# A change to a kernel

A Trainium2 kernel in Tile. Each change is traced through the code before it is run; then its result is given, and at the end why.

## The inputs

From the reference program:

~~~python
D_MODEL = 1024
BATCH = 1
SEQ = 512
DEPTH = 1
GRID_W = 64
CTX_LEN = 256
N_HEADS = 4
D_KEY = D_MODEL // 2
D_VAL = D_MODEL
HEAD_K = D_KEY // N_HEADS
HEAD_V = D_VAL // N_HEADS
DECAY_RANK = 16
DECAY_TAU = 16.0
CHUNK = 64
D_CONV = D_MODEL
CONV_W = 3
D_FF = ((-(-8 * D_MODEL // 3)) + 255) // 256 * 256
EPS = 1e-6
IN_SPLITS = (D_KEY, D_KEY, D_VAL, D_VAL, 2 * DECAY_RANK, D_CONV, D_CONV, D_CONV, D_MODEL, D_MODEL)
N_IN = sum(IN_SPLITS)
kernel_name = "hybrid_gla_shortconv_dit_block"
_drawn_inputs = setup_inputs
def setup_inputs(seed: int = 0) -> dict:
    key = jax.random.key(seed)
    ks = jax.random.split(key, 20)
    nrm = lambda k, shape, s: jax.random.normal(k, shape, jnp.float32) * s
    return {
        "x": nrm(ks[0], (BATCH, SEQ, D_MODEL), 1.0),
        "c": nrm(ks[1], (BATCH, D_MODEL), 1.0),
        "ctx": nrm(ks[2], (BATCH, CTX_LEN, D_MODEL), 1.0),
        "c_ctx": nrm(ks[3], (D_MODEL,), 1.0),
        "w_ada": nrm(ks[4], (DEPTH, D_MODEL, 6 * D_MODEL), 0.5 * D_MODEL ** -0.5),
        "b_ada": nrm(ks[5], (DEPTH, 6 * D_MODEL), 0.01),
        "g_mix": 1.0 + nrm(ks[6], (DEPTH, D_MODEL), 0.02),
        "w_in": nrm(ks[7], (DEPTH, D_MODEL, N_IN), D_MODEL ** -0.5),
        "w_dec_up": nrm(ks[8], (DEPTH, 2, DECAY_RANK, D_KEY), DECAY_RANK ** -0.5),
        "b_dec": nrm(ks[9], (DEPTH, 2, D_KEY), 0.1),
        "g_head": 1.0 + nrm(ks[10], (DEPTH, HEAD_V), 0.02),
        "w_gla_out": nrm(ks[11], (DEPTH, D_VAL, D_MODEL), D_VAL ** -0.5),
        "w_conv": nrm(ks[12], (DEPTH, CONV_W, D_CONV), CONV_W ** -0.5),
        "w_conv_out": nrm(ks[13], (DEPTH, D_CONV, D_MODEL), D_CONV ** -0.5),
        "w_mix_out": nrm(ks[14], (DEPTH, D_MODEL, D_MODEL), D_MODEL ** -0.5),
        "g_ffn": 1.0 + nrm(ks[15], (DEPTH, D_MODEL), 0.02),
        "w_ffn_in": nrm(ks[16], (DEPTH, D_MODEL, 2 * D_FF), D_MODEL ** -0.5),
        "w_ffn_out": nrm(ks[17], (DEPTH, D_FF, D_MODEL), D_FF ** -0.5),
        "g_final": 1.0 + nrm(ks[18], (D_MODEL,), 0.02),
    }
def setup_inputs(seed=0):
    import zlib
    import numpy as np
    out = dict(_drawn_inputs(seed))
    spreads = {}
    factors = {'ctx': 14.554,
     'c_ctx': 22.611,
     'b_ada': 4.45,
     'g_mix': 6.622,
     'w_dec_up': 3.214,
     'b_dec': 64.0,
     'g_head': 176.717,
     'g_ffn': 64.0,
     'g_final': 23.818}
    for name, (base, spread) in spreads.items():
        noise = np.random.default_rng([zlib.crc32(name.encode()), seed]).standard_normal(out[name].shape)
        drawn = base * np.exp(spread * noise) if base else spread * noise
        out[name] = __import__('jax').numpy.asarray(drawn.astype(out[name].dtype))
    for name, factor in factors.items():
        out[name] = (out[name] * factor).astype(out[name].dtype)
    return out
~~~

## The kernel

This version passes the check below. Parts that the changes do not touch are left out, as marked.

~~~python
from contextlib import ExitStack
import concourse.bass as bass
import concourse.tile as tile
from concourse import mybir
from concourse._compat import with_exitstack
from concourse.masks import make_identity
F32 = mybir.dt.float32
F32R = mybir.dt.float32r
BF16 = mybir.dt.bfloat16
U8 = mybir.dt.uint8
AF = mybir.ActivationFunctionType
ALU = mybir.AluOpType
PSUM = bass.MemoryType.PSUM
P = 128
D = 1024
KT = D // P
T = 512
TC = 256
NT = T // P
NC_ = TC // P
H = 4
HV = 256
CH = 64
DFF = 2816
FT = DFF // P
EPS = 1e-6
INV_TAU = 1.0 / 16.0
QSCALE = 128.0 ** -0.5
ORDER0 = "17 B 3 B 4 B 6 B 9 B 1 F0 5 B 1 kt0 1 A 4 F1 kv0 4 kt1 1 A 1 A 2 kv1 3 A 3 o 8 A 13 ot"
ORDER = "10 B 1 B 2 B 6 B 9 B 4 B F0 17 kt0 F1 A 2 kv0 2 kt1 11 kv1 A A 1 A A 2 o 33 ot"
ORDER3 = "3 B 4 B 3 B 12 B 4 B B 9 F1 F0 11 kt0 5 kv0 2 kt1 11 kv1 13 o 10 ot"
CQ, CK, CV, CG, CD = 0, 512, 1024, 2048, 3072
CCB, CCC, CCH, CGA, CGB = 3104, 4128, 5152, 6176, 7200
R_GM, R_GF, R_BA, R_GH, R_BD, R_WC, R_N = 0, 8, 16, 64, 66, 74, 98
@with_exitstack
def hybrid_block(ctx: ExitStack, tc: tile.TileContext, x, c, ctxt, c_ctx, w_ada, b_ada, g_mix, w_in,
                 w_dec_up, b_dec, g_head, w_gla_out, w_conv, w_conv_out, w_mix_out, g_ffn,
                 w_ffn_in, w_ffn_out, g_final, out):
    nc = tc.nc
    x, ctxt, out = x[0], ctxt[0], out[0]
    w_ada, w_in, w_gla_out, w_conv_out, w_mix_out = (w[0] for w in (w_ada, w_in, w_gla_out, w_conv_out, w_mix_out))
    w_ffn_in, w_ffn_out = w_ffn_in[0], w_ffn_out[0]
    cst = ctx.enter_context(tc.tile_pool(name="cst", bufs=1))
    wp = ctx.enter_context(tc.tile_pool(name="wp", bufs=3))
    up = ctx.enter_context(tc.tile_pool(name="up", bufs=1))
    sm = ctx.enter_context(tc.tile_pool(name="sm", bufs=4))
    ps = ctx.enter_context(tc.tile_pool(name="ps", bufs=8, space=PSUM))
    NU = 10
    NX = 29
    G3 = 4
    def u2(name, dt=F32, shape=(P, 512)):
        return up.tile(list(shape), dt, tag="u2", name=name, bufs=NU)
    def uv(name, dt=F32, shape=(P, 512)):
        return up.tile(list(shape), dt, tag="uv", name=name, bufs=6)
    def hbig(name):
        t = [up.tile([P, 4, T], F32R, tag="hb", name=f"{name}{i}", bufs=4) for i in range(4)]
        return t[:2], t[2:]
    def uh(name, dt=F32, shape=(P, 512)):
        return up.tile(list(shape), dt, tag="uh", name=name, bufs=8)
    def uo(name, dt=F32, shape=(P, 512)):
        return up.tile(list(shape), dt, tag="uo", name=name, bufs=8)
    def ux(name, dt=F32, shape=(P, 512)):
        return ep.tile(list(shape), dt, tag="ux", name=name, bufs=NX)
    def bank(name, shape=(P, 512)):
        return ps.tile(list(shape), F32, tag="ps", name=name, bufs=3)
    def gbank(name, shape=(P, 512)):
        return ps.tile(list(shape), F32, tag="pg", name=name, bufs=5)
    pinned = [False]
    def pin(ins):
        if pinned[0]:
            tc.keep_in_program_order(ins)
    class Pinned:
        def __init__(self, engine):
            self.engine = engine
        def __getattr__(self, op):
            return lambda *a, **k: pin(getattr(self.engine, op)(*a, **k))
    act_, dve = Pinned(nc.scalar), Pinned(nc.vector)
    def f32(ap):
        return ap.bitcast(F32)
    def split(src, hi, lo):
        act_.copy(hi, src)
        dve.tensor_sub(lo, src, f32(hi))
    def raw_unit(src, name):
        a, b = src.shape[0] // P, src.shape[1]
        r = wp.tile([P, a, b], F32, tag="raw", name=f"r_{name}", bufs=4)
        nc.sync.dma_start(r, src.rearrange("(a p) b -> p a b", p=P))
        return r
    def split_raw(r, name):
        shp = list(r.shape)
        hi = wp.tile(shp, F32R, tag="whi", name=f"h_{name}", bufs=4)
        lo = wp.tile(shp, F32R, tag="wlo", name=f"l_{name}", bufs=4)
        split(r, hi, lo)
        return hi, lo
    class Slab:
        def __init__(self, w, c0, n, name, k0=0, k1=KT):
            per = 1024 // n
            self.u = []
            for k in range(k0, k1, per):
                e = min(k + per, k1)
                hl = split_raw(raw_unit(w[k * P:e * P, c0:c0 + n], f"{name}_{k}"), f"{name}_{k}")
                self.u += [(hl, i) for i in range(e - k)]
            self.k0 = k0
        def at(self, k, cs):
            (hi, lo), i = self.u[k - self.k0]
            return hi[:, i, cs], lo[:, i, cs]
    def pe_pin(ins):
        if pinned[0]:
            tc.keep_in_program_order(ins)
    def mm(*a, **k):
        pe_pin(nc.tensor.matmul(*a, **k))
    def tr(*a):
        pe_pin(nc.tensor.transpose(*a))
    def mm3(o, a, b, start, stop):
        mm(o, a[0], b[0], start=start, stop=False)
        mm(o, a[0], b[1], start=False, stop=False)
        mm(o, a[1], b[0], start=False, stop=stop)
    def rstd_of(ss, n, width, name):
        r = sm.tile([P, n], F32, tag=f"rs{n}", name=f"rs_{name}")
        act_.activation(r, ss, AF.Sqrt, bias=eps, scale=1.0 / width)
        dve.reciprocal(r, r)
        return r
    hp = tc.alloc_tile_pool(name="hp", bufs=1)
    def token_load(i):
        if i < NT:
            xt = hp.tile([P, D], F32, tag="xt", name=f"xt{i}", bufs=4)
            nc.sync.dma_start(xt, x[i * P:(i + 1) * P, :])
        else:
            xt = wp.tile([P, D], F32, tag="raw", name=f"xt{i}", bufs=4)
            nc.sync.dma_start(xt, ctxt[(i - NT) * P:(i - NT + 1) * P, :])
        return xt
    c_rows = cst.tile([16, P], F32, name="c_rows")
    nc.sync.dma_start(c_rows[0:8, :], c.rearrange("o (r f) -> (o r) f", f=P))
    nc.sync.dma_start(c_rows[8:16, :], c_ctx.rearrange("(r f) -> r f", f=P))
    xts = [token_load(i) for i in range(NT)]
    ident = cst.tile([P, P], F32, name="ident")
    make_identity(nc, ident)
    vrow = u2("vrow")
    vec = cst.tile([P, R_N], F32, name="vec")
    def small_vectors(vs):
        for r0, src in vs:
            n = src.shape[1] // P
            for d in range(src.shape[0]):
                nc.sync.dma_start(vrow[r0 + d * n:r0 + (d + 1) * n, :P], src[d:d + 1, :].rearrange("o (r f) -> (o r) f", f=P))
    small_vectors(((R_GM, g_mix), (R_GF, g_ffn), (R_BA, b_ada)))
    eps = cst.tile([P, 1], F32, name="eps")
    nc.vector.memset(eps, EPS)
    ones = cst.tile([P, P], F32R, name="ones")
    smask = cst.tile([P, TC + T], BF16, name="smask")
    nc.vector.memset(smask, 1.0)
    nc.vector.memset(smask.rearrange("p (n c) -> p n c", c=CH)[:, :, 0:1], 0.0)
    zeros = cst.tile([P, T], BF16, name="zeros")
    nc.vector.memset(zeros, 0.0)
    masks = []
    for d in range(2):
        m = u2(f"m{d}")
        if d == 0:
            nc.vector.memset(m[:, P:2 * P], 1.0)
            nc.vector.tensor_copy(ones, m[:, P:2 * P])
        s = 1 if d == 0 else -1
        nc.gpsimd.memset(m, 1.0)
        nc.gpsimd.affine_select(out=m[:, :P], in_=m[:, :P], compare_op=ALU.is_ge, fill=0.0, base=0,
                                pattern=[[s, P]], channel_multiplier=-s)
        mk = cst.tile([P, NT, P], U8, name=f"mask{d}")
        for s_ in range(NT):
            nc.vector.tensor_copy(mk[:, s_, :], m[:, :P])
        masks.append(mk)
    TP = []
    for d in range(2):
        t = cst.tile([P, NT, P], F32, name=f"TP{d}")
        nc.vector.memset(t, 0.0)
        TP.append(t)
    cps = bank("cps")
    nc.tensor.transpose(cps[:, :16], c_rows, ident[:16, :16])
    c2 = cst.tile([P, 16], F32, name="c2")
    nc.scalar.activation(c2, cps[:, :16], AF.Silu)
    root = sm.tile([P, 1], F32, tag="ss", name="root")
    nc.scalar.activation(root, c2[:, 0:1], AF.Sqrt, bias=eps, scale=0.0)
    c2v = c2.rearrange("p (s k) -> p k s", s=2)
    cw = u2("cw", F32, (P, KT, 32))
    nc.vector.memset(cw, 0.0)
    nc.vector.tensor_copy(cw[:, :, 0:2], c2v)
    sel = hp.tile([P, 2], F32, name="sel")
    nc.vector.tensor_add(sel, ident[:, 0:2], ident[:, 32:34])
    for g_ in (64, 96):
        nc.vector.tensor_add(sel, sel, ident[:, g_:g_ + 2])
    xsT = hp.tile([P, KT, T], F32, name="xsT")
    def normed(i, xt):
        junk = u2(f"junk{i}", BF16, (P, D))
        ss = sm.tile([P, 1], F32, tag="ss", name=f"ss{i}")
        act_.activation(junk, xt, AF.Square, accum_out=ss)
        dve.tensor_scalar_mul(xt, xt, rstd_of(ss, 1, D, f"x{i}"))
    def turn(i, xt, dst, j):
        for hh_ in range(2):
            tp = gbank(f"xtp{i}_{hh_}", (P, 4, P))
            for k in range(4):
                tr(tp[:, k, :], xt[:, (hh_ * 4 + k) * P:(hh_ * 4 + k + 1) * P], ident)
            (act_.copy if hh_ == 0 else dve.tensor_copy)(dst[hh_][:, :, j * P:(j + 1) * P], tp)
    modT = cst.tile([P, KT, 2, 2], F32, name="modT")
    gs = cst.tile([P, KT, 2], F32, name="gs")
    def ada_load(p_):
        us = []
        src = w_ada[:, :2 * D].rearrange("(k p) (s f) -> p k s f", p=P, s=2)[:, :, :, p_ * 256:(p_ + 1) * 256]
        if p_ < 2:
            for k in range(0, KT, 2):
                if p_ == 0:
                    t = wp.tile([P, 2, 2, 256], F32, tag="raw", name=f"wa{p_}{k}", bufs=4)
                else:
                    t = hp.tile([P, 2, 2, 256], F32, tag="wa", name=f"wa{p_}{k}", bufs=4)
                for i in range(2):
                    nc.sync.dma_start(t[:, i], src[:, k + i])
                us += [t[:, i].rearrange("p s f -> p (s f)") for i in range(2)]
        else:
            for k in range(KT):
                t = (uh if p_ == 2 else uo)(f"wa{p_}{k}", F32, (P, 2, 256))
                nc.sync.dma_start(t, src[:, k])
                us.append(t.rearrange("p s f -> p (s f)"))
        return us
    def ada_rows(p_, us):
        rows = gbank(f"ada{p_}")
        for k in range(KT):
            g_ = 32 * (k % 4)
            mm(rows[g_:g_ + 32, :], cw[:, k, :], us[k], start=k < 4, stop=k >= KT - 4)
        rsb = u2(f"adar{p_}")
        dve.tensor_copy(rsb, rows)
        return rsb
    hhi, hlo = hbig("h")
    h = [(hhi[k // 4][:, k % 4, :], hlo[k // 4][:, k % 4, :]) for k in range(KT)]
    hc = []
    def mod_split(src, f, j, hi, lo):
        g_, sh = gs[:, f, j:j + 1], modT[:, f, 0, j:j + 1]
        act_.activation(hi, src, AF.Identity, scale=g_, bias=sh)
        dve.tensor_scalar(src, src, g_, sh, ALU.mult, ALU.add)
        dve.tensor_sub(lo, src, f32(hi))
    def mod_cols(p_, rsb):
        cp = gbank(f"adac{p_}")
        for i in range(4):
            mm(cp[:, 2 * i:2 * i + 2], rsb[:, i * P:(i + 1) * P], sel, start=True, stop=True)
        fs = slice(2 * p_, 2 * p_ + 2)
        ba = vec[:, R_BA:R_BA + 2 * KT].rearrange("p (s f) -> p f s", s=2)
        dve.tensor_tensor(modT[:, fs], cp[:, 0:8].rearrange("p (s f c) -> p f s c", f=2, s=2),
                          ba[:, fs, :].unsqueeze(3).broadcast_to([P, 2, 2, 2]), ALU.add)
        dve.scalar_tensor_tensor(gs[:, fs, :], modT[:, fs, 1, :], 1.0,
                                 vec[:, R_GM + 2 * p_:R_GM + 2 * p_ + 2].unsqueeze(2).broadcast_to([P, 2, 2]), ALU.add, ALU.mult)
    def modulate(f):
        mod_split(xsT[:, f, :], f, 0, *h[f])
    def wdu_load():
        wraw = u2("wraw")
        whi_ = u2("wdhi", F32R)
        for d in range(2):
            for r in range(4):
                nc.sync.dma_start(wraw[d * 64 + r * 16:d * 64 + r * 16 + 16, :], w_dec_up[0, d])
        return wraw, whi_
    def wdu_split(wraw, whi_):
        dve.tensor_copy(whi_, wraw)
        for d in range(2):
            a = d * 64
            dve.tensor_copy(wdu[a:a + 32, :], f32(whi_)[a:a + 32, :])
            dve.tensor_sub(wdu[a + 32:a + 64, :], wraw[a + 32:a + 64, :], f32(whi_)[a + 32:a + 64, :])
    wdu = cst.tile([P, 512], F32R, name="wdu")
    ddT = cst.tile([P, TC + T], F32R, name="ddT")
    def proj(slab, j, name, rhs=None, lo=0, n=T, o=None):
        o = bank(name) if o is None else o
        for _ in proj_steps(slab, j, o, rhs, lo, n):
            pass
        return o
    def proj_steps(slab, j, o, rhs=None, lo=0, n=T):
        rhs = rhs or h
        for k in range(KT):
            if k:
                yield
            mm3(o[:, lo:lo + n], slab.at(k, slice(j * P, (j + 1) * P)),
                (rhs[k][0][:, lo:lo + n], rhs[k][1][:, lo:lo + n]), k == 0, k == KT - 1)
    def run(steps):
        for _ in steps:
            pass
    pr = [dict(v=[None] * (NC_ + NT)) for _ in range(H)]
    stv = [u2(f"st{i}", F32, (P, 4, P)) for i in range(2)]
    def v_load(hd, q):
        return raw_unit(w_in[q * 512:(q + 1) * 512, CV + hd * HV:CV + (hd + 1) * HV], f"v{hd}_{q}")
    def v_split(hd, q, r):
        hi, lo = split_raw(r, f"v{hd}_{q}")
        pr[hd].setdefault("vw", []).extend((hi[:, i, :], lo[:, i, :]) for i in range(4))
    def kq_load(hd, q):
        t = wp.tile([P, 4, 256], F32, tag="raw", name=f"r_kq{hd}_{q}", bufs=4)
        nc.sync.dma_start(t[:, :, 0:P], w_in[q * 512:(q + 1) * 512, CK + hd * P:CK + (hd + 1) * P].rearrange("(a p) b -> p a b", p=P))
        nc.sync.dma_start(t[:, :, P:], w_in[q * 512:(q + 1) * 512, CQ + hd * P:CQ + (hd + 1) * P].rearrange("(a p) b -> p a b", p=P))
        return t
    def slab_split(store, key, q, r, name):
        if key not in store:
            store[key] = Slab.__new__(Slab)
            store[key].u, store[key].k0 = [], 0
        hl = split_raw(r, name)
        store[key].u += [(hl, i) for i in range(4)]
    def kq_split(hd, q, r):
        slab_split(pr[hd], "kq", q, r, f"kq{hd}_{q}")
    def v_tile(hd, i):
        units = pr[hd]["vw"]
        o = bank(f"v{hd}_{i}")
        for k in range(KT):
            yield
            a = hc[k] if i < NC_ else h[k]
            j = (i if i < NC_ else i - NC_) * P
            mm3(o[:, :HV], (a[0][:, j:j + P], a[1][:, j:j + P]), units[k], k == 0, k == KT - 1)
        v_done(hd, i, o)
    def v_done(hd, i, o):
        if i % 2 == 0:
            pr[hd]["vt", i // 2] = uv(f"v{hd}_{i // 2}", F32R, (P, 2, HV)), u2(f"vl{hd}_{i // 2}", F32R, (P, 2, HV))
        t = tuple(w_[:, i % 2, :] for w_ in pr[hd]["vt", i // 2])
        split(o[:, :HV], *t)
        pr[hd]["v"][i] = t
        if hd == 0:
            st = stv[i // 4][:, i % 4, :].rearrange("p (d m l r) -> p d m l r", d=2, m=2, l=2)
            ddr = o[:, HV:HV + 32].rearrange("p (d r) -> p d r", d=2)
            ddh = sm.tile([P, 2, 16], F32R, tag="ddh", name=f"ddh{i}", bufs=2)
            act_.copy(ddh, ddr)
            act_.copy(st[:, :, :, 0, :], f32(ddh).unsqueeze(2).broadcast_to([P, 2, 2, 16]))
            dve.tensor_tensor(st[:, :, :, 1, :], ddr.unsqueeze(2).broadcast_to([P, 2, 2, 16]),
                              f32(ddh).unsqueeze(2).broadcast_to([P, 2, 2, 16]), ALU.subtract)
    def k_tile(hd, ctx_):
        if "kT" not in pr[hd]:
            pr[hd]["kT"] = gp.tile([P, TC + T], F32, tag="kT", name=f"kT{hd}", bufs=2)
        kT = pr[hd]["kT"]
        if ctx_:
            o = bank(f"kc{hd}")
            yield
            yield from proj_steps(pr[hd]["kq"], 0, o, hc, 0, TC)
            act_.copy(kT[:, :TC], o[:, :TC])
        else:
            o = bank(f"kl{hd}")
            yield
            yield from proj_steps(pr[hd]["kq"], 0, o)
            act_.copy(kT[:, TC:], o)
    def q_tile(hd):
        o = bank(f"q{hd}")
        yield
        yield from proj_steps(pr[hd]["kq"], 1, o)
        pr[hd]["qT"] = gp.tile([P, T], F32, tag="qT", name=f"qT{hd}", bufs=2)
        dve.tensor_scalar_mul(pr[hd]["qT"], o, QSCALE)
    def ddt(a, e):
        tp = gbank(f"ddt{a}")
        for i in range(a, e):
            tr(tp[:, (i - a) * P:(i - a + 1) * P], stv[i // 4][:, i % 4, :], ident)
        dve.tensor_copy(ddT[:, a * P:e * P], tp[:, :(e - a) * P])
    NW = HV + 32
    def w0_load(p_):
        r = hp.tile([P, 2, NW + 256], F32, tag="wr", name=f"r_w0{p_}", bufs=3)
        for d0, c0, n in ((0, CV, HV), (HV, CD, 32), (NW, CK, P), (NW + P, CQ, P)):
            nc.sync.dma_start(r[:, :, d0:d0 + n], w_in[p_ * 256:(p_ + 1) * 256, c0:c0 + n].rearrange("(a p) b -> p a b", p=P))
        return r
    def w0_at(k, a, e):
        return tuple(w_[:, k % 2, a:e] for w_ in w0[k // 2])
    def gather_v(os, src, k, passes=False, base=0):
        if passes:
            for a, b in ((0, 0), (0, 1), (1, 0)):
                for i, o in enumerate(os, base):
                    mm(o[:, :NW], src[k][a][:, i * P:(i + 1) * P], w0_at(k, 0, NW)[b],
                       start=k == 0 and a + b == 0, stop=k == KT - 1 and a == 1)
            return
        for i, o in enumerate(os, base):
            mm3(o[:, :NW], tuple(w_[:, i * P:(i + 1) * P] for w_ in src[k]), w0_at(k, 0, NW), k == 0, k == KT - 1)
    def gather(o, c0, src, k, n=T):
        mm3(o[:, :n], w0_at(k, c0, c0 + P), tuple(w_[:, :n] for w_ in src[k]), k == 0, k == KT - 1)
    w0 = []
    def warm(n):
        for _ in range(n):
            mm(vo[0], zeros[:, :P], zeros, start=True, stop=True)
    vo = [bank(f"v0_{NC_}")]
    was, wrs = [], []
    for p_ in range(4):
        if p_:
            wrs.append(w0_load(p_))
        was.append(ada_load(p_))
        if p_ == 0:
            wrs.append(w0_load(p_))
        if p_ == 1:
            xcs = [token_load(NT + i) for i in range(NC_)]
    small_vectors(((R_GH, g_head), (R_BD, b_dec[0]), (R_WC, w_conv[0])))
    wdu_ = wdu_load()
    lat = (xsT[:, :4, :], xsT[:, 4:, :])
    pinned[0] = True
    normed(0, xts[0])
    for i in range(NT):
        if i + 1 < NT:
            normed(i + 1, xts[i + 1])
        turn(i, xts[i], lat, i)
    vps = bank("vps")
    tr(vps[:, :64], vrow[:64, :P], ident[:64, :64])
    dve.tensor_copy(vec[:, :64], vps[:, :64])
    rsb = ada_rows(0, was[0])
    warm(4)
    mod_cols(0, rsb)
    warm(6)
    def w0_split(p_):
        w0.append(split_raw(wrs[p_], f"w0{p_}"))
    def mod_lo(f):
        g_, sh = gs[:, f, 0:1], modT[:, f, 0, 0:1]
        src = xsT[:, f, :]
        dve.tensor_scalar(src, src, g_, sh, ALU.mult, ALU.add)
        dve.tensor_sub(h[f][1], src, f32(h[f][0]))
    w0.append(tuple(wp.tile([P, 2, NW + 256], F32R, tag=t, name=f"{t}_w00", bufs=4) for t in ("whi", "wlo")))
    act_.copy(w0[0][0], wrs[0])
    act_.activation(h[0][0], xsT[:, 0, :], AF.Identity, scale=gs[:, 0, 0:1], bias=modT[:, 0, 0, 0:1])
    dve.tensor_sub(w0[0][1], wrs[0], f32(w0[0][0]))
    mod_lo(0)
    modulate(1)
    vo += [(bank if i < 3 else gbank)(f"v0_{NC_ + i}") for i in range(1, NT)]
    ko, qo = gbank("kl0"), gbank("q0")
    def mod_ctx(f):
        t = uh(f"hc{f}", F32R, (P, 2, TC))
        mod_split(xcT[f // 4][:, f % 4, :], f, 1, t[:, 0, :], t[:, 1, :])
        hc.append((t[:, 0, :], t[:, 1, :]))
    def gather_kq(k):
        gather(ko, NW, h, k)
        gather(qo, NW + P, h, k)
    for k in range(KT):
        p_ = k // 2 + 1
        more = k % 2 == 1 and p_ < 4
        if more:
            w0_split(p_)
            gather_v(vo[:2], h, k)
            rsb = ada_rows(p_, was[p_])
            gather_kq(k - 1)
            mod_cols(p_, rsb)
            modulate(2 * p_)
            modulate(2 * p_ + 1)
            gather_v(vo[2:], h, k, base=2)
            if p_ > 1:
                for f in range(2 * p_ - 4 if p_ == 2 else 2 * p_ - 2, 2 * p_):
                    mod_ctx(f)
        else:
            gather_v(vo, h, k, passes=k == 0)
        if k % 2 or k >= 6:
            gather_kq(k)
        if k == 1:
            for i in range(NC_):
                normed(NT + i, xcs[i])
        if k == 2:
            xcT = [wp.tile([P, 4, TC], F32, tag="raw", name=f"xcT{i}", bufs=4) for i in range(2)]
            for i in range(NC_):
                turn(NT + i, xcs[i], xcT, i)
        if k == 6:
            for f in (6, 7):
                mod_ctx(f)
    hp.release()
    gp = tc.alloc_tile_pool(name="gp", bufs=1)
    og = []
    kT0 = pr[0]["kT"] = gp.tile([P, TC + T], F32, tag="kT", name="kT0", bufs=2)
    act_.copy(kT0[:, TC:], ko)
    pr[0]["qT"] = gp.tile([P, T], F32, tag="qT", name="qT0", bufs=2)
    dve.tensor_scalar_mul(pr[0]["qT"], qo, QSCALE)
    vc = [gbank(f"v0_{i}") for i in range(NC_)]
    kc = gbank("kc0")
    for i in range(NT):
        v_done(0, NC_ + i, vo[i])
    def head0_gather():
        for k in range(KT + 2):
            if k < KT:
                gather_v(vc, hc, k)
            if k >= 2:
                gather(kc, NW, hc, k - 2, TC)
            if k == 1:
                wdu_split(*wdu_)
            if k == KT - 1:
                ddt(NC_, NC_ + NT)
                vps2 = gbank("vps2")
                tr(vps2[:, :R_N], vrow[:R_N, :P], ident[:R_N, :R_N])
                dve.tensor_copy(vec[:, 64:], vps2[:, 64:R_N])
    def head0_ctx():
        for i in range(NC_):
            v_done(0, i, vc[i])
        act_.copy(kT0[:, :TC], kc[:, :TC])
    def g3(name, bufs):
        return gp.tile([P, TC + T], F32, tag="g3", name=name, bufs=bufs)
    NCH, NLC, NS = (TC + T) // CH, T // CH, (TC + T) // P
    orders = [list(range(NS)), [1, 0] + list(range(NS - 1, NC_ - 1, -1))]
    def decays(hd):
        t1s, las, bs = [], [], []
        for d in range(2):
            bd = vec[:, R_BD + d * H + hd:R_BD + d * H + hd + 1]
            t1, la = g3(f"t1_{hd}{d}", G3), g3(f"la_{hd}{d}", G3)
            for (o0, n_) in ((0, TC), (TC, T)):
                z = gbank(f"z{hd}{d}{o0}")
                mm(z[:, :n_], wdu[d * 64:(d + 1) * 64, hd * P:(hd + 1) * P], ddT[d * 64:(d + 1) * 64, o0:o0 + n_],
                                 start=True, stop=True)
                act_.activation(t1[:, o0:o0 + n_], z[:, :n_], AF.Abs, bias=bd)
                dve.tensor_scalar(la[:, o0:o0 + n_], z[:, :n_], bd, 0.0, ALU.add, ALU.min)
            t1s.append(t1)
            las.append(la)
            yield
        for d in range(2):
            act_.activation(t1s[d], t1s[d], AF.Exp, scale=-1.0)
        yield
        for d in range(2):
            act_.activation(t1s[d], t1s[d], AF.Ln, bias=1.0)
            dve.tensor_sub(las[d], t1s[d], las[d])
            b = g3(f"b_{hd}{d}", G3)
            if d == 0:
                dve.tensor_tensor_scan(b, smask, las[d], 0.0, ALU.mult, ALU.add)
            else:
                dve.tensor_tensor_scan(b[:, ::-1], smask, las[d][:, ::-1], 0.0, ALU.mult, ALU.add)
            bs.append(b)
            if d == 0:
                yield
        pr[hd]["b"] = bs
    def scaled(hd):
        kT, qT = pr[hd]["kT"], pr[hd]["qT"]
        pr[hd].update(parts=[], k2s=[None, None], q2s=[None, None], decs=[None, None], kts=[None, None], states=[{}, {}])
        def first(d):
            bc = pr[hd]["b"][d].rearrange("p (n c) -> p n c", c=CH)
            mid, last = (CH // 2 - 1, CH - 1) if d == 0 else (CH // 2, 0)
            lat = bc[:, TC // CH:, :]
            X1 = gp.tile([P, NLC, CH], F32, tag="g2", name=f"X1_{hd}{d}", bufs=6)
            dve.tensor_tensor(X1, lat, lat[:, :, mid:mid + 1].broadcast_to([P, NLC, CH]), ALU.subtract)
            k2 = g3(f"k2_{hd}{d}", G3)
            dve.tensor_tensor(k2.rearrange("p (n c) -> p n c", c=CH), bc, bc[:, :, last:last + 1].broadcast_to([P, NCH, CH]), ALU.subtract)
            return bc[:, :, last], X1.rearrange("p n c -> p (n c)"), k2
        def exps1(d, X1):
            q1 = gp.tile([P, T], F32, tag="g2", name=f"q1_{hd}{d}", bufs=6)
            k1 = gp.tile([P, T], F32, tag="g2", name=f"k1_{hd}{d}", bufs=6)
            act_.activation(q1, X1, AF.Exp, scale=-INV_TAU)
            act_.activation(k1, X1, AF.Exp, scale=INV_TAU)
            return q1, k1
        def exps2(d, ends, k2):
            q2 = gp.tile([P, T], F32, tag="g2", name=f"q2_{hd}{d}", bufs=6)
            act_.activation(q2, pr[hd]["b"][d][:, TC:], AF.Exp, scale=-INV_TAU)
            act_.activation(k2, k2, AF.Exp, scale=INV_TAU)
            ed = sm.tile([P, NCH], F32, tag="ed", name=f"ed{hd}{d}")
            act_.activation(ed, ends, AF.Exp, scale=-INV_TAU)
            return q2, ed
        e0, X0, k20 = first(0)
        q10, k10 = exps1(0, X0)
        yield
        e1, X1, k21 = first(1)
        q20, ed0 = exps2(0, e0, k20)
        yield
        dve.tensor_mul(q10, q10, qT)
        dve.tensor_mul(k10, k10, kT[:, TC:])
        q11, k11 = exps1(1, X1)
        yield
        dve.tensor_mul(q20, q20, qT)
        dve.tensor_mul(k20, k20, kT)
        pr[hd]["parts"].append((q10, k10, q20, k20, ed0, 0, 1))
        q21, ed1 = exps2(1, e1, k21)
        yield
        dve.tensor_mul(q11, q11, qT)
        dve.tensor_mul(k11, k11, kT[:, TC:])
        yield
        dve.tensor_mul(q21, q21, qT)
        dve.tensor_mul(k21, k21, kT)
        pr[hd]["parts"].append((q11, k11, q21, k21, ed1, 1, 0))
    def scores(hd, d):
        q1, k1, q2, k2, ed, first_half, second_half = pr[hd]["parts"][d]
        F = gbank(f"F{hd}{d}", (P, NT, P))
        mm(F.rearrange("p s c -> p (s c)"), zeros[:, :P], zeros, start=True, stop=True)
        HC = CH // 2
# ... lines 556 to 573 left out
        dec = sm.tile([P, NS], F32, tag="dec", name=f"dec{hd}{d}")
# ... lines 575 to 578 left out
    def keys(hd, d):
        kt = gp.tile([P, NS - 1, P], F32R, tag="kt", name=f"kt{hd}{d}", bufs=2)
        parts = []
        for a, e in ((0, 2), (2, NS - 1)):
            tp = gbank(f"kt{hd}{d}{a}", (P, 4, P))
            for i in range(a, e):
                s_ = orders[d][i]
                tr(tp[:, i - a, :], pr[hd]["k2s"][d][:, s_ * P:(s_ + 1) * P], ident)
            kl = u2(f"ktl{hd}{d}{a}", F32R, (P, e - a, P))
            split(tp[:, :e - a, :], kt[:, a:e, :], kl)
            parts += [(kt[:, a + i, :], kl[:, i, :]) for i in range(e - a)]
        pr[hd]["kts"][d] = parts
    def recur(hd, d):
        v, kts, decs, states = (pr[hd][n] for n in ("v", "kts", "decs", "states"))
        S = None
        if d == 1:
            pf = gp.tile([P, T], F32, tag="g2", name=f"pf{hd}", bufs=6)
            dve.tensor_add(pf, TP[0].rearrange("p s c -> p (s c)"), TP[1].rearrange("p s c -> p (s c)"))
            pr[hd]["pf"] = [gp.tile([P, T], F32R, tag="g2", name=f"pf{i}{hd}", bufs=6) for i in "hl"]
            split(pf, *pr[hd]["pf"])
        kv = [gbank(f"kv{hd}{d}{i}", (P, 2, HV)) for i in range(3)]
        for i, s_ in enumerate(orders[d][:-1]):
            mm3(kv[i // 2][:, i % 2, :], kts[d][i], v[s_], True, True)
        for i, s_ in enumerate(orders[d][:-1]):
            Sn = gp.tile([P, HV], F32, tag="S", name=f"S{hd}{d}{s_}", bufs=9)
            if S is None:
                dve.tensor_copy(Sn, kv[i // 2][:, i % 2, :])
            else:
                dve.scalar_tensor_tensor(Sn, S, decs[d][:, s_:s_ + 1], kv[i // 2][:, i % 2, :], ALU.mult, ALU.add)
            S = Sn
            states[d][orders[d][i + 1]] = S
    def outputs(hd):
        v, q2s, states = (pr[hd][n] for n in ("v", "q2s", "states"))
        pf = pr[hd]["pf"]
        ss = sm.tile([P, NT], F32, tag="sso", name=f"sso{hd}")
        ops = []
        for s_ in range(NT):
            sl = slice(s_ * P, (s_ + 1) * P)
            if s_ % 2 == 0:
                ob = gbank(f"o{hd}{s_}", (P, 2, HV))
            o = ob[:, s_ % 2, :]
            mm3(o, tuple(w_[:, sl] for w_ in pf), v[NC_ + s_], True, False)
            for d in range(2):
                mm(o, q2s[d][:, sl], states[d][NC_ + s_], start=False, stop=d == 1)
            ops.append(o)
        for s_ in range(NT):
            junk = gp.tile([P, HV], F32, tag="junk", name=f"ju{hd}{s_}")
            act_.activation(junk, ops[s_], AF.Square, accum_out=ss[:, s_:s_ + 1])
        pr[hd]["o"] = ops, rstd_of(ss, NT, HV, f"o{hd}")
    def turned(hd):
        ops, r = pr[hd]["o"]
        ot = [gbank(f"ot{hd}{j}") for j in range(2)]
        for s_ in range(NT):
            on = gp.tile([P, HV], F32, tag="on", name=f"on{hd}{s_}", bufs=2)
            act_.mul(on, ops[s_], r[:, s_:s_ + 1])
            for j in range(2):
                tr(ot[j][:, s_ * P:(s_ + 1) * P], on[:, j * P:(j + 1) * P], ident)
        for j in range(2):
            t = uo(f"og{hd}{j}")
            dve.tensor_scalar_mul(t, ot[j], vec[:, R_GH + j:R_GH + j + 1])
            og.append(t)
    mg = [None] * KT
    slabs = {}
    def g_tile(hd, j):
        o = bank(f"g{hd}_{j}")
        yield
        yield from proj_steps(slabs["g", hd], j, o)
        t = gp.tile([P, T], F32, tag="sg", name=f"sg{hd}_{j}", bufs=3)
        if hd == 0:
            dve.tensor_copy(t, o)
            g_open.append((j, t))
            return
        for i, t_ in g_open:
            act_.activation(t_, t_, AF.Silu)
            dve.tensor_mul(og[i], og[i], t_)
        g_open.clear()
        act_.activation(t, o, AF.Silu)
        dve.tensor_mul(og[2 * hd + j], og[2 * hd + j], t)
    g_open = []
    def gb_tile(p_, j):
        o = bank(f"gb{p_}{j}")
        yield
        yield from proj_steps(slabs["gb", p_], j, o)
        mg[2 * p_ + j] = uh(f"m{p_}{j}")
        act_.activation(mg[2 * p_ + j], o, AF.Sigmoid)
    G_ORDER = [("g", 1), ("g", 2), ("gb", 0), ("gb", 1), ("gb", 2), ("g", 3), ("gb", 3)]
    queue = [("g", 0, q) for q in range(2)] + [(a, n_, q) for n_ in range(1, H) for a in ("v", "kq") for q in range(2)] + [(a, n_, q) for a, n_ in G_ORDER for q in range(2)]
    loaded = []
    def load_unit():
        if len(loaded) < len(queue):
            a, n_, q = queue[len(loaded)]
            if a == "v":
                r = v_load(n_, q)
            elif a == "kq":
                r = kq_load(n_, q)
            else:
                c0 = (CG if a == "g" else CGB) + n_ * 256
                r = raw_unit(w_in[q * 512:(q + 1) * 512, c0:c0 + 256], f"{a}{n_}_{q}")
            loaded.append(r)
    splits = [0]
    def split_unit():
        i = splits[0]
        splits[0] += 1
        a, n_, q = queue[i]
        if a == "v":
            v_split(n_, q, loaded[i])
        elif a == "kq":
            kq_split(n_, q, loaded[i])
        else:
            slab_split(slabs, (a, n_), q, loaded[i], f"{a}{n_}_{q}")
        load_unit()
    def fills(hd):
        if hd < 0:
            for j in range(2):
                yield from g_tile(0, j)
        elif hd + 1 < H:
            n_ = hd + 1
            for i in range(NC_ + NT):
                yield from v_tile(n_, i)
            for t in (k_tile(n_, True), k_tile(n_, False), q_tile(n_)):
                yield from t
        else:
            for a, p_ in G_ORDER:
                for j in range(2):
                    yield from (g_tile if a == "g" else gb_tile)(p_, j)
    for _ in range(4):
        load_unit()
    stages = {hd: dict(A=decays(hd), B=scaled(hd)) for hd in range(H)}
    head0_gather()
    split_unit()
    split_unit()
    head0_ctx()
    SPLITS0 = (5, 9)
    SPLITS = (3, 34, 60, 61)
    SPLITS1 = (25, 34, 60, 61)
    SPLITS3 = (8, 15, 24, 29, 42, 46, 48, 58, 71, 76, 79, 96)
    work, nwork = fills(-1), 0
    def fill(n, hd):
        nonlocal nwork
        for _ in range(n):
            if nwork in (SPLITS0 if hd < 0 else SPLITS1 if hd == 0 else SPLITS if hd + 1 < H else SPLITS3):
                split_unit()
            next(work, None)
            nwork += 1
    fill(4, -1)
    ddt(0, NC_)
    for _ in range(2):
        next(stages[0]["A"])
    fill(5, -1)
    next(stages[0]["A"])
    fill(8, -1)
    run(stages[0]["A"])
    for hd in range(H):
        work, nwork = fills(hd), 0
        for p_ in ((ORDER0 if hd == 0 else ORDER) if hd + 1 < H else ORDER3).split():
            if p_ == "A":
                if hd + 1 < H:
                    next(stages[hd + 1]["A"], None)
            elif p_ == "B":
                next(stages[hd]["B"], None)
            elif p_ in ("ot", "o"):
                (turned if p_ == "ot" else outputs)(hd)
            elif p_[0] in "Fk":
                dict(F=scores, kt=keys, kv=recur)[p_[:-1]](hd, int(p_[-1]))
            else:
                fill(int(p_), hd)
        if hd + 1 < H:
            run(stages[hd + 1]["A"])
            fill(73 - nwork, hd)
    fill(113 - nwork, H - 1)
    pinned[0] = False
    gp.release()
    ep = ctx.enter_context(tc.tile_pool(name="ep", bufs=1))
    mod2 = cst.tile([P, KT], F32, name="mod2")
    gates = {}
    ada_todo = [(2, q) for q in range(4)] + [(3, q) for q in range(4)] + [(4, q) for q in range(4)] + [(5, q) for q in range(4)]
    ada_open = []
    def ada_tick():
        for m, q, acc in ada_open:
            o = gbank(f"ad{m}{q}")
            if m != 3:
                for i in range(2):
                    nc.tensor.matmul(o[:, :256], ones, acc[:, i, :], start=i == 0, stop=i == 1)
                g_ = gates[m][q // 2][:, (q % 2) * 256:(q % 2 + 1) * 256]
# ... lines 763 to 773 left out
        if m != 3 and q == 0:
            gates[m] = [u2(f"gt{m}{i}") for i in range(2)]
            for i in range(2):
                nc.sync.dma_start(gates[m][i], b_ada[0, m * D + i * 512:m * D + (i + 1) * 512].partition_broadcast(P))
        acc = u2(f"acc{m}{q}", F32, (P, 256))
        for z in range(2):
            c0 = m * D + q * 256
            w_ = raw_unit(w_ada[z * 512:(z + 1) * 512, c0:c0 + 256], f"wa{m}{q}_{z}")
            for k in range(4):
                ck = c2[:, z * 4 + k:z * 4 + k + 1]
# ... lines 784 to 792 left out
    ROWS, GW = T // CH, 64
    cu = []
    for pr in range(KT // 2):
        ada_tick()
        sl_ = Slab(w_in, CCC + pr * 256, 256, f"cc{pr}")
        ccs = []
        for j in range(2):
# ... lines 800 to 803 left out
        ada_tick()
        sl_ = Slab(w_in, CCH + pr * 256, 256, f"ch{pr}")
        ucs = []
        for j in range(2):
# ... lines 808 to 817 left out
        ada_tick()
        sl_ = Slab(w_in, CCB + pr * 256, 256, f"cb{pr}")
        for j in range(2):
            o = proj(sl_, j, f"cb{pr}{j}")
# ... lines 822 to 827 left out
    def branch_gate(pr):
        sl_ = Slab(w_in, CGA + pr * 256, 256, f"ga{pr}")
        for j in range(2):
            o = proj(sl_, j, f"ga{pr}{j}")
            sas[pr, j] = ux(f"sa{pr}{j}")
            nc.scalar.activation(sas[pr, j], o, AF.Sigmoid)
# ... lines 834 to 861 left out
    for i in range(2):
        gf = uo(f"gf{i}")
        nc.sync.dma_start(gf, g_ffn[0, i * 512:(i + 1) * 512].partition_broadcast(P))
        nc.vector.scalar_tensor_tensor(gates[4][i], gates[4][i], 1.0, gf, ALU.add, ALU.mult)
    x1 = []
    for t in range(NT):
        xt = [uo(f"x1_{t}{i}") for i in range(2)]
        for i in range(2):
            nc.sync.dma_start(xt[i], x[t * P:(t + 1) * P, i * 512:(i + 1) * 512])
        x1.append(xt)
    sso = cst.tile([P, NT, 2], F32, name="ssm")
    h2h, h2l = hbig("h2")
    h2 = [(h2h[k // 4][:, k % 4, :], h2l[k // 4][:, k % 4, :]) for k in range(KT)]
    xgs = {}
    def scale2(t):
        ss = sm.tile([P, 1], F32, tag="ss", name=f"s2_{t}")
        dve.tensor_add(ss, sso[:, t, 0:1], sso[:, t, 1:2])
        r = rstd_of(ss, 1, D, f"f{t}")
        return lambda: gained2(t, r)
    def gained2(t, r):
        for q in range(2):
            xgs[t, q] = u2(f"xg{t}{q}")
            dve.scalar_tensor_tensor(xgs[t, q], x1[t][q], r, gates[4][q], ALU.mult, ALU.mult)
    tps = {}
    def turn2(t):
        for q in range(2):
            tp = tps[t, q] = (gbank if t < 2 else bank)(f"x1t{t}{q}", (P, 4, P))
            for k in range(4):
                tr(tp[:, k, :], xgs[t, q][:, k * P:(k + 1) * P], ident)
    def add2(t, q):
        tmp = tps[t, q, 0] = u2(f"h2t{t}{q}", F32, (P, 4, P))
        dve.tensor_tensor(tmp, tps[t, q], mod2[:, 4 * q:4 * q + 4].unsqueeze(2).broadcast_to([P, 4, P]), ALU.add)
    def split2(t, q):
        split(tps[t, q, 0], h2h[q][:, :, t * P:(t + 1) * P], h2l[q][:, :, t * P:(t + 1) * P])
    def shift2(t):
        for q in range(2):
            tmp = tps[t, q, 0] = u2(f"h2t{t}{q}", F32, (P, 4, P))
            for k in range(4):
                act_.activation(tmp[:, k, :], tps[t, q][:, k, :], AF.Identity, bias=mod2[:, 4 * q + k:4 * q + k + 1])
            split2(t, q)
    def residual(t, ch, o):
        tmp = u2(f"mt{ch}{t}")
        dve.tensor_mul(tmp, o, gates[2][ch])
        dve.tensor_add(x1[t][ch], x1[t][ch], tmp)
        act_.activation(tmp, x1[t][ch], AF.Square, accum_out=sso[:, t, ch:ch + 1])
    def mix(t, ch, sl_, after=None):
        o = bank(f"mx{ch}{t}")
        for k in range(KT):
            mm3(o, tuple(a[:, t * P:(t + 1) * P] for a in me[k]), sl_.at(k, slice(0, 512)), k == 0, k == KT - 1)
            if after and k in after:
                after[k]()
        return o
# ... lines 914 to 918 left out
    raws = {}
    for a, c0 in (("fa", 0), ("fb", DFF)):
        for q in range(2):
            raws[a, q] = raw_unit(w_ffn_in[q * 512:(q + 1) * 512, c0:c0 + 256], f"{a}0_{q * 4}")
    ff0 = {}
    def ff_split(a, q):
        slab_split(ff0, a, q, raws[a, q], f"{a}0_{q * 4}")
    def steps_of(t):
        if t < NT - 1:
            return None
        def a1():
            add2(1, 0)
            ff_split("fa", 0)
            split2(1, 0)
        def a3():
            add2(1, 1)
            ff_split("fa", 1)
            split2(1, 1)
        def a5():
            gains[2]()
            ff_split("fb", 0)
# ... lines 940 to 955 left out
    for pr in range(FT // 2):
        if pr == 0:
            todo = [(ff0["fa"], 0), (ff0["fa"], 1), (ff0["fb"], 0), (ff0["fb"], 1)]
            obs = [gbank(f"f{pr}{i}") for i in range(4)]
            for c0 in (0, 256):
                for i, ((sl_, j), o) in enumerate(zip(todo, obs)):
                    proj(sl_, j, "", rhs=h2, lo=c0, n=256, o=o)
                    if c0 == 0 and i in (0, 2):
                        turn2(2 + i // 2)
                        shift2(2 + i // 2)
# ... lines 966 to 980 left out
    for i in range(2):
        nc.sync.dma_start(gfb[i], g_final[i * 512:(i + 1) * 512].partition_broadcast(P))
    sso = cst.tile([P, NT, 3], F32, name="ssf")
    KL = 14
    for ch in range(2):
# ... lines 986 to 991 left out
        for k, t, (o, a, e, _) in steps:
            mm3(o[:, :e - a], tuple(w_[:, t * P:(t + 1) * P] for w_ in act[k]), sl_.at(k, slice(a, e)), k == 0, k == FT - 1)
        for t in range(NT):
# ... lines 995 to 1002 left out
            else:
                ss = sm.tile([P, 1], F32, tag="ss", name=f"sf{t}")
# ... lines 1005 to 1010 left out
                for i in range(2):
                    nc.sync.dma_start(out[t * P:(t + 1) * P, i * 512:(i + 1) * 512], x1[t][i])
_INS = ["x", "c", "ctx", "c_ctx", "w_ada", "b_ada", "g_mix", "w_in", "w_dec_up", "b_dec", "g_head", "w_gla_out",
        "w_conv", "w_conv_out", "w_mix_out", "g_ffn", "w_ffn_in", "w_ffn_out", "g_final"]
_OUTS = [((1, 512, 1024), "float32")]
def kernel(**inputs):
# ... lines 1017 to 1023 left out
    for name in _INS:
        a = _np.ascontiguousarray(inputs[name])
        arrays[f"in_{name}_dram"] = a
        args.append(nc.dram_tensor(f"in_{name}_dram", a.shape, _mybir.dt.from_np(a.dtype), kind="ExternalInput").ap())
    for i, (shape, dtype) in enumerate(_OUTS):
        dt = _mybir.dt.from_np(_np.dtype(dtype))
        args.append(nc.dram_tensor(f"out_{i}_dram", shape, dt, kind="ExternalOutput").ap())
# ... lines 1031 to 1035 left out
~~~

## The check

Each version is built for the chip and then run in the instruction-level simulator with its race detector on. The run must end, and the outputs must be finite and agree with the reference within bounds. A version can fail by a data race, a semaphore race, a deadlock, NaN or inf, wrong values, a read of memory that it has not written, or a refusal by the build. The simulator fills memory that was never written with NaN and refuses most reads of bytes that still belong to an earlier tile. Tile gives a tile its slot at its first write; tiles of one tag take their slots in the order in which the code first writes them, while other ready work may be reordered; a deadlock over slots is found when the kernel is built.

## Change 1, to the kernel above

~~~diff
--- before.py
+++ after.py
@@ -120,13 +120,11 @@
         dve.reciprocal(r, r)
         return r
     hp = tc.alloc_tile_pool(name="hp", bufs=1)
+    def queue_pin(ins):
+        tc.keep_in_program_order(ins)
     def token_load(i):
-        if i < NT:
-            xt = hp.tile([P, D], F32, tag="xt", name=f"xt{i}", bufs=4)
-            nc.sync.dma_start(xt, x[i * P:(i + 1) * P, :])
-        else:
-            xt = wp.tile([P, D], F32, tag="raw", name=f"xt{i}", bufs=4)
-            nc.sync.dma_start(xt, ctxt[(i - NT) * P:(i - NT + 1) * P, :])
+        xt = hp.tile([P, D], F32, tag="xt", name=f"xt{i}", bufs=4)
+        queue_pin(nc.sync.dma_start(xt, x[i * P:(i + 1) * P, :] if i < NT else ctxt[(i - NT) * P:(i - NT + 1) * P, :]))
         return xt
     c_rows = cst.tile([16, P], F32, name="c_rows")
     nc.sync.dma_start(c_rows[0:8, :], c.rearrange("o (r f) -> (o r) f", f=P))
@@ -207,12 +205,12 @@
                 else:
                     t = hp.tile([P, 2, 2, 256], F32, tag="wa", name=f"wa{p_}{k}", bufs=4)
                 for i in range(2):
-                    nc.sync.dma_start(t[:, i], src[:, k + i])
+                    queue_pin(nc.sync.dma_start(t[:, i], src[:, k + i]))
                 us += [t[:, i].rearrange("p s f -> p (s f)") for i in range(2)]
         else:
             for k in range(KT):
                 t = (uh if p_ == 2 else uo)(f"wa{p_}{k}", F32, (P, 2, 256))
-                nc.sync.dma_start(t, src[:, k])
+                queue_pin(nc.sync.dma_start(t, src[:, k]))
                 us.append(t.rearrange("p s f -> p (s f)"))
         return us
     def ada_rows(p_, us):
@@ -345,7 +343,7 @@
     def w0_load(p_):
         r = hp.tile([P, 2, NW + 256], F32, tag="wr", name=f"r_w0{p_}", bufs=3)
         for d0, c0, n in ((0, CV, HV), (HV, CD, 32), (NW, CK, P), (NW + P, CQ, P)):
-            nc.sync.dma_start(r[:, :, d0:d0 + n], w_in[p_ * 256:(p_ + 1) * 256, c0:c0 + n].rearrange("(a p) b -> p a b", p=P))
+            queue_pin(nc.sync.dma_start(r[:, :, d0:d0 + n], w_in[p_ * 256:(p_ + 1) * 256, c0:c0 + n].rearrange("(a p) b -> p a b", p=P)))
         return r
     def w0_at(k, a, e):
         return tuple(w_[:, k % 2, a:e] for w_ in w0[k // 2])
@@ -376,6 +374,8 @@
             xcs = [token_load(NT + i) for i in range(NC_)]
     small_vectors(((R_GH, g_head), (R_BD, b_dec[0]), (R_WC, w_conv[0])))
     wdu_ = wdu_load()
+    g0raw = [raw_unit(w_in[q * 512:(q + 1) * 512, CG:CG + 256], f"g0_{q}") for q in range(2)]
+    slabs = {}
     lat = (xsT[:, :4, :], xsT[:, 4:, :])
     pinned[0] = True
     normed(0, xts[0])
@@ -441,6 +441,9 @@
         if k == 6:
             for f in (6, 7):
                 mod_ctx(f)
+            wdu_split(*wdu_)
+            for q in range(2):
+                slab_split(slabs, ("g", 0), q, g0raw[q], f"g0_{q}")
     hp.release()
     gp = tc.alloc_tile_pool(name="gp", bufs=1)
     og = []
@@ -458,8 +461,6 @@
                 gather_v(vc, hc, k)
             if k >= 2:
                 gather(kc, NW, hc, k - 2, TC)
-            if k == 1:
-                wdu_split(*wdu_)
             if k == KT - 1:
                 ddt(NC_, NC_ + NT)
                 vps2 = gbank("vps2")
@@ -638,7 +639,6 @@
             dve.tensor_scalar_mul(t, ot[j], vec[:, R_GH + j:R_GH + j + 1])
             og.append(t)
     mg = [None] * KT
-    slabs = {}
     def g_tile(hd, j):
         o = bank(f"g{hd}_{j}")
         yield
@@ -663,7 +663,7 @@
         act_.activation(mg[2 * p_ + j], o, AF.Sigmoid)
     G_ORDER = [("g", 1), ("g", 2), ("gb", 0), ("gb", 1), ("gb", 2), ("g", 3), ("gb", 3)]
     queue = [("g", 0, q) for q in range(2)] + [(a, n_, q) for n_ in range(1, H) for a in ("v", "kq") for q in range(2)] + [(a, n_, q) for a, n_ in G_ORDER for q in range(2)]
-    loaded = []
+    loaded = list(g0raw)
     def load_unit():
         if len(loaded) < len(queue):
             a, n_, q = queue[len(loaded)]
@@ -675,7 +675,7 @@
                 c0 = (CG if a == "g" else CGB) + n_ * 256
                 r = raw_unit(w_in[q * 512:(q + 1) * 512, c0:c0 + 256], f"{a}{n_}_{q}")
             loaded.append(r)
-    splits = [0]
+    splits = [2]
     def split_unit():
         i = splits[0]
         splits[0] += 1
@@ -701,12 +701,12 @@
             for a, p_ in G_ORDER:
                 for j in range(2):
                     yield from (g_tile if a == "g" else gb_tile)(p_, j)
-    for _ in range(4):
+    for _ in range(2):
         load_unit()
     stages = {hd: dict(A=decays(hd), B=scaled(hd)) for hd in range(H)}
     head0_gather()
-    split_unit()
-    split_unit()
+    load_unit()
+    load_unit()
     head0_ctx()
     SPLITS0 = (5, 9)
     SPLITS = (3, 34, 60, 61)
~~~

### Trace

1. The hunks, in diff order.
 - `queue_pin` is new; it calls `tc.keep_in_program_order` on a DMA.
 - `token_load` takes all six `xt` tiles from `hp` tag `xt` (bufs=4); tiles 4 and 5 came from `wp` tag `raw`.
 - The DMAs of `ada_load` and `w0_load` are pinned.
 - `g0raw` takes two `raw` tiles after `wdu_load`; `slabs` is created there.
 - At the end of trip `k == 6`, `wdu_split` and two `slab_split` calls are added, on tags `whi`/`wlo` (bufs=4 each).
 - `wdu_split` leaves `head0_gather`, and the later `slabs = {}` goes.
 - `loaded` starts as `g0raw`, `splits` at 2; two `load_unit` calls come before `head0_gather`, two after it in place of the `split_unit` calls.

2. Tag `xt`: does the load of tile 4 block the pinned queue for ever? Slots 0..3 hold xt0..xt3. xt4 needs xt0 released, that is `normed(0)` and `turn(0)`. These need `ident`, `eps`, a `junk` slot, PSUM and the xt0 load, which is earlier in the queue. `turn(0)` writes `xsT` and reads nothing that is loaded behind xt4. The u2 tag has 10 slots; by then vrow, m0, m1, cw and wraw have been taken in code order, and the wraw DMAs carry no pin, so they are not tied behind xt4. Nothing circular is visible here.

3. Tag `wr` has 3 slots for 4 loads. `w0_load(3)` waits for `wrs[0]`, released after `act_.copy(w0[0][0], wrs[0])` and `dve.tensor_sub(w0[0][1], ...)`. Those come after `ada_rows(0, was[0])`, whose loads were queued first. `ada_load(3)` sits behind `w0_load(3)` and is needed at k=5; the release happens before the k loop. That closes too.

4. Tag `raw`: first writes run wa00, wa02, wa04, wa06, g0_0, g0_1, xcT0, xcT1, then two queue units, then two more. g0_0 takes the slot of wa00 after `ada_rows(0)`; xcT0 and xcT1 take the slots of wa04 and wa06 at k=2. The two units loaded before `head0_gather` take the slots of g0_0 and g0_1, once these have been split. The last two take those of xcT, after the `mod_ctx` calls. The `raw` order itself holds no cycle, but it hangs on the g0 split finishing.

5. Bookkeeping: `queue[0]` and `queue[1]` are ("g", 0, 0) and ("g", 0, 1), which `loaded = list(g0raw)` matches. With two plus two `load_unit` calls, six units are loaded and two are split, the same as before. `slabs["g", 0]` is filled under the key that `g_tile(0, j)` reads. Names resolve.

6. Tag `whi`, 4 slots: who holds them when g0_0 is split? w0[0] is written before the loop, and w0[1], w0[2], w0[3] by `w0_split(p_)` at k=1, 3, 5. So all four slots are full at k=6, and the same is true of `wlo`. The added `slab_split` calls `split`, whose `act_.copy(hi, src)` is the fifth first write in `whi`. It needs w0[0] released.

7. When is w0[0] read last? Not in the k loop. `head0_gather` reads it through `gather_v(vc, hc, k)` at k=0 and k=1, and through `gather(kc, NW, hc, k - 2, TC)` at trips k=2 and k=3, where `w0_at(0, ...)` and `w0_at(1, ...)` both index `w0[0]`. w0[1], needed by g0_1, is read last at trips 4 and 5. All of these matmuls come later in the code than the split. Can they run while ACT waits on the slot?

8. The matmuls at k=7 and the two `vc` banks need neither ACT nor DVE work placed after the split: `mod_ctx(6)` and `mod_ctx(7)` are before it. So PE can reach `head0_gather`. The banks decide the rest.

9. Tag `pg` has 5 banks. In the loop, vo for i=3 uses `gbank` (i=1, 2 use `bank`), and `ko`, `qo` are gbanks: three held until evacuated. The two others rotate through `ada`, `adac` and `xtp` tiles; the last of those is `adac3` at k=5, read by `mod_cols(3)` and then free. `vc` takes those two at trip k=0 of `head0_gather`. `kc`, first written at trip k=2, needs a sixth bank, so one of v0_5, kl0 and q0 has to be released first.

10. Who releases these? kl0: `act_.copy(kT0[:, TC:], ko)`. q0: `dve.tensor_scalar_mul(pr[0]["qT"], qo, QSCALE)`. v0_5: `v_done(0, NC_ + i, vo[i])`, using `split` on ACT and DVE. All stand after the k loop. `pinned[0]` is True, so `act_` and `dve` calls keep program order on their engine. On ACT, the kl0 copy is behind the `whi` copy of g0_0. On DVE, the q0 multiply is behind `dve.tensor_sub(lo, src, f32(hi))` of g0_0, which needs that same `hi`, and a `wlo` slot too. The `vc` banks are evacuated only by `v_done` in `head0_ctx`, later still.

11. The circle is therefore: ACT's copy into g0_0 `hi` waits for w0[0]'s slot; that slot waits for the `kc` matmuls of trips k=2 and 3; `kc` waits for a `pg` bank; the bank waits for the evacuation of kl0, q0 or v0_5; the evacuation waits in pinned order behind the g0_0 split. Could PE skip `kc`? Its matmuls are pinned as well, and w0[0] cannot be released without them.

12. Before the change, these splits ran after `head0_gather`, with ko, qo and vo evacuated ahead of it, so the circle was open. Moving `wdu_split` alone makes none: its u2 tile `whi_` and `wdu` need no w0 slot.

13. Weighing: the queue pins and the `xt` and `raw` moves hold on the printed lines. `ada_tick`, `kernel` and `scores` are partly left out and lie after this point or outside it. The slot circle does not depend on timing, since the pins fix every order in it; slots are assigned while the kernel is built, so the build should find that nothing can proceed. The forecast is a deadlock over slots.

Verdict before the run: it deadlocks (chance of passing: 4 in 100).

### Result

The version deadlocked.

~~~text
DeadlockException: Deadlock detected!
Tile h_g0_0_658 (needed by I-660, InstTensorCopy from kernel.py::76) is waiting for a slot of tag 'whi' of pool 'wp' (bufs=4); all of that tag's slots are held by h_w01_383, h_w02_487, h_w03_567, whi_w00_356.
Tile r_kq1_0_808 (needed by I-809, InstDMACopy from kernel.py::283) is waiting for a slot of tag 'raw' of pool 'wp' (bufs=4); all of that tag's slots are held by r_g0_0_245, r_g0_1_247, r_v1_0_723, r_v1_1_725.
Tile kc0_694 (needed by I-745, InstMatmult from kernel.py::110) is waiting for a slot of tag 'pg' of pool 'ps' (bufs=5); all of that tag's slots are held by kl0_369, q0_370, v0_0_692, v0_1_693, v0_5_368.
If the tiles on a line above must be live at the same time, raise bufs= for their tag or give some of them another tag.
  line 1031, in kernel: with _tile.TileContext(nc) as tc:
~~~

## Trying a fix

Step 11 found this circle: `h_g0_0` waits for `whi_w00`; `kc0`, whose matmuls read it, waits for a `pg` bank behind pinned evacuations. `r_kq1_0` waits for the unsplit `r_g0_0`. The two g0 splits belong after `head0_gather()`; the early loads can stay.

~~~diff
--- before.py
+++ after.py
@@ -443,6 +443,4 @@
                 mod_ctx(f)
             wdu_split(*wdu_)
-            for q in range(2):
-                slab_split(slabs, ("g", 0), q, g0raw[q], f"g0_{q}")
     hp.release()
     gp = tc.alloc_tile_pool(name="gp", bufs=1)
@@ -706,4 +704,6 @@
     stages = {hd: dict(A=decays(hd), B=scaled(hd)) for hd in range(H)}
     head0_gather()
+    for q in range(2):
+        slab_split(slabs, ("g", 0), q, g0raw[q], f"g0_{q}")
     load_unit()
     load_unit()
~~~

The evacuations of `kl0`, `q0` and `v0_5` now precede the splits, so `kc0` can get a bank and the last reads of `w0[0]` and `w0[1]` can run before their slots are reused. Both g0 tiles are split before `r_kq1_0` needs a `raw` slot. No tile is added. The remaining risk is a later fault in the pinned DMA order or the earlier `wdu_split`, hidden until now; the `u2` count leaves room for the latter. Chance of passing: 89 in 100.

The patched version passed the check.

The run confirms that splitting g0 after `head0_gather()` cures the fault for the check; the patched version was not run on a chip. The rest of the change stays, including the early g0 loads and the earlier `wdu_split`. What is given up is the early g0 split at `k == 6`, with any overlap of it with the gather. The remaining hunks passed together, so none is proven alone.

## Why change 1 failed

The rule is that a tile takes a slot only when every use of the earlier holder is done. The message names the waiting tiles and the tiles that hold the slots. When all of a tag's slots are held, a first write that is pinned ahead of work which the uses of every holder need can therefore never get its slot.

Before the change, the two `split_unit()` calls stood after `head0_gather()`, so the last readers of `w0[0]` and `w0[1]` came first in the code.

On a chip. The build stops while the instructions are being ordered, so no program exists and nothing reaches a chip.

The trace in hindsight. The forecast was right, by the right cause. Steps 6 to 11 decided it.

Step 4 is false: "The two units loaded before `head0_gather` take the slots of g0_0 and g0_1". In the message, r_v1_0 and r_v1_1 hold slots beside r_g0_0 and r_g0_1, so they took the slots that xcT0 and xcT1 had freed. "The last two take those of xcT" is false too: r_kq1_0 waits while g0 holds two slots.

The doubts about the queue pins, tag `xt` and tag `wr` are settled for the build and the simulator, since the patched version keeps them and passes. Step 2 rested partly on how the builder treats unpinned DMAs.

To carry over. When a first write is moved earlier into a full tag, find the last use of the tile whose slot it takes. Then check whether anything that this use waits for is held behind the first write; here it was the evacuation of a PSUM bank, pinned behind the split.
